# A change to a kernel

A Trainium2 kernel in raw Bass for eight cores. Each change is traced through the code before it is run; then its result is given, and at the end why.

## The inputs

From the reference program:

~~~python
D_MODEL = 1024
BATCH = 8
SEQ = 4096
DEPTH = 1
POOL_WIDTH = D_MODEL // 2
POOL_WINDOWS = (2, 4, 8, 16)
POOL_GROUPS = len(POOL_WINDOWS)
POOL_GROUP_DIM = POOL_WIDTH // POOL_GROUPS
HEAD_DIM = 64
ATTN_WIDTH = D_MODEL - POOL_WIDTH
ATTN_HEADS = ATTN_WIDTH // HEAD_DIM
MIX_WIDTH = POOL_WIDTH + ATTN_WIDTH
MOBA_BLOCK = 256
MOBA_TOPK = 3
Q_CHUNK = 128
ROPE_THETA = 10000.0
MEM_LEN = 256
XATTN_HEADS = 4
XATTN_HEAD_DIM = D_MODEL // XATTN_HEADS
D_FF = 2816
CONV_WIDTH = 3
EPS = 1e-6
def setup_inputs(seed: int = 0) -> dict:
    key = jax.random.key(seed)
    ks = jax.random.split(key, 24)
    f32 = jnp.float32
    def nrm(k, shape, scale):
        return jax.random.normal(k, shape, f32) * scale
    def gain(k, shape):
        return 1.0 + 0.1 * jax.random.normal(k, shape, f32)
    L = DEPTH
    return {
        'x': jax.random.normal(ks[0], (BATCH, SEQ, D_MODEL), f32),
        'mem': jax.random.normal(ks[1], (BATCH, MEM_LEN, D_MODEL), f32),
        'norm_mix_g': gain(ks[2], (L, D_MODEL)),
        'w_in': nrm(ks[3], (L, D_MODEL, POOL_WIDTH + 3 * ATTN_WIDTH), D_MODEL ** -0.5),
        'pool_w': nrm(ks[4], (L, POOL_GROUPS, POOL_GROUP_DIM, POOL_GROUP_DIM), POOL_GROUP_DIM ** -0.5),
        'pool_scale': gain(ks[5], (L, POOL_WIDTH)),
        'q_norm_g': gain(ks[6], (L, HEAD_DIM)),
        'k_norm_g': gain(ks[7], (L, HEAD_DIM)),
        'w_out': nrm(ks[8], (L, MIX_WIDTH, D_MODEL), MIX_WIDTH ** -0.5),
        'norm_xattn_g': gain(ks[9], (L, D_MODEL)),
        'norm_mem_g': gain(ks[10], (L, D_MODEL)),
        'w_xq': nrm(ks[11], (L, D_MODEL, D_MODEL), D_MODEL ** -0.5),
        'w_xkv': nrm(ks[12], (L, D_MODEL, 2 * D_MODEL), D_MODEL ** -0.5),
        'xq_norm_g': gain(ks[13], (L, XATTN_HEAD_DIM)),
        'xk_norm_g': gain(ks[14], (L, XATTN_HEAD_DIM)),
        'w_xo': nrm(ks[15], (L, D_MODEL, D_MODEL), D_MODEL ** -0.5),
        'norm_ffn_g': gain(ks[16], (L, D_MODEL)),
        'w_up': nrm(ks[17], (L, D_MODEL, 2 * D_FF), D_MODEL ** -0.5),
        'conv_w': nrm(ks[18], (L, CONV_WIDTH, 2 * D_FF), CONV_WIDTH ** -0.5),
        'conv_b': nrm(ks[19], (L, 2 * D_FF), 0.01),
        'w_down': nrm(ks[20], (L, D_FF, D_MODEL), D_FF ** -0.5),
    }
~~~

## The kernel

This version passes the check below. Parts that the changes do not touch are left out, as marked.

~~~python
from contextlib import ExitStack
import numpy as np
import concourse.bass as bass
import concourse.mybir as mybir
from concourse.bass_utils import run_bass_kernel_spmd
F32 = mybir.dt.float32
BF16 = mybir.dt.bfloat16
AF = mybir.ActivationFunctionType
ALU = mybir.AluOpType
P = 128
T = 512
NT = 8
S = 4096
D = 1024
KC = 8
DFF = 2816
NC = 22
# ... lines 18 to 21 left out
V_GMIX, V_GX, V_GMEM, V_GFFN, V_PSC, V_QG, V_KG, V_XQG, V_XKG, V_CW, V_CB, NV = 0, 8, 16, 24, 32, 36, 37, 38, 40, 42, 174, 218
C_ID, C_ONES, C_BONES, C_TRI, C_ROT, NCB = 0, 128, 256, 384, 512, 640
# ... lines 24 to 47 left out
def together(i):
    a = i + 1
    units = attention_units(a) if a < NT else []
    squares = list(range(KC)) if a + 1 < NT else []
# ... lines 52 to 73 left out
    for n, (e, k0, k1) in enumerate(pieces):
# ... lines 75 to 88 left out
        order.append(("mm", (e, k0, k1)))
# ... lines 90 to 116 left out
def build_program():
# ... lines 118 to 122 left out
    xT = din("xT", [D, S]).rearrange("(c p) t -> p c t", p=P)
    memT = din("memT", [D, 256]).rearrange("(c p) t -> p c t", p=P)
# ... lines 125 to 129 left out
    w_xkv = din("w_xkv", [8, P, 2048])
# ... lines 131 to 133 left out
    pool_w = din("pool_w", [4, P, P]).rearrange("g c d -> c g d")
# ... lines 135 to 137 left out
    cst_d = din("cst", [P, NCB])
    oneh_d = din("oneh", [16, S])
    invc_d = din("invc", [P, 64])
    yT = nc.dram_tensor("yT", [D, S], F32, kind="ExternalOutput").ap().rearrange("(c p) t -> p c t", p=P)
# ... lines 142 to 145 left out
    KR = sb("KR", [P, 2, S], BF16)
    XK = sb("XK", [P, 8, 256], BF16)
    XV = sb("XV", [P, 2, D], BF16)
    WR = sb("WR", [P, SLOTS, 2048], BF16)
    XT = sb("XT", [P, KC, T], F32)
    XS = sb("XS", [P, 4, T], F32)
    OST = sb("OST", [P, 2, T], F32)
    HT = sb("HT", [P, KC, T], BF16)
    HT1 = sb("HT1", [P, KC, T], BF16)
    QTA = sb("QTA", [P, 8, T], BF16)
    MIX = sb("MIX", [P, 8, T], BF16)
    PT = sb("PT", [P, 4, T], BF16)
    R_N = sb("R_N", [P, T], F32)
    R_1 = sb("R_1", [P, T], F32)
    SQX = sb("SQX", [P, 2, T], BF16)
    SCR = sb("SCR", [P, 11744], F32)
    CB = sb("CB", [P, NCB], BF16)
    VEC = sb("VEC", [P, NV], F32)
    PW = sb("PW", [P, 4, P], BF16)
# ... lines 165 to 169 left out
    BB = sb("BB", [P, 320], BF16)
# ... lines 171 to 178 left out
    ACTT = bf(0, NC * T).rearrange("p (c t) -> p c t", c=NC)
# ... lines 180 to 189 left out
    XQ = bf(0, 4096).rearrange("p (c t) -> p c t", c=8)
    XO = bf(2048, 4096).rearrange("p (c t) -> p c t", c=8)
    R2x = [f32(4096 + 512 * j, 512) for j in range(2)]
    RDEN = f32(5120, 512)
    MTF = f32(0, 2048).rearrange("p (c t) -> p c t", c=8)
# ... lines 195 to 202 left out
    SQM = bf(10432, 1024).rearrange("p (s t) -> p s t", s=2)
    SQA = bf(10944, 1024).rearrange("p (s t) -> p s t", s=2)
    IDENT = CB[:, C_ID:C_ID + 128]
    ONES = CB[:, C_ONES:C_ONES + 128]
    BONES = CB[:, C_BONES:C_BONES + 128]
    TRI = CB[:, C_TRI:C_TRI + 128]
    ROTM = CB[:, C_ROT:C_ROT + 128]
    VEPS = EPSV[:, 0:1]
    DD = [nc.alloc_psum_tensor(f"dd{j}", [P, 1024], F32) for j in range(4)]
    PSB = [DD[k // 2][:, (k % 2) * 512:(k % 2 + 1) * 512] for k in range(8)]
    B_O, B_ROT, B_SQ = 4, 6, 7
    def vcol(c):
# ... lines 215 to 222 stand in the diff
    ld_k = [sem(f"ld_k{s}") for s in range(2)]
    ld_w = [sem(f"ld_w{s}") for s in range(SLOTS)]
    pe_sm, pe_mk, pe_mv, pe_s1, pe_qk, pe_sa, pe_rot, pe_gate, pe_v, pe_bias, pe_u, pe_pw, pe_s, pe_o = (
        sem(n) for n in ("pe_sm", "pe_mk", "pe_mv", "pe_s1", "pe_qk", "pe_sa", "pe_rot", "pe_gate", "pe_v", "pe_bias",
                         "pe_u", "pe_pw", "pe_s", "pe_o"))
    pe_wo, pe_ss, pe_xq, pe_sx, pe_xs, pe_xd, pe_xo, pe_xw, pe_up, pe_dn = (
        sem(n) for n in ("pe_wo", "pe_ss", "pe_xq", "pe_sx", "pe_xs", "pe_xd", "pe_xo", "pe_xw", "pe_up", "pe_dn"))
    a_sm, a_rm, a_s1, a_rn1, a_sa, a_r2, a_xsb, a_v, a_bias, a_pt = (
        sem(n) for n in ("a_sm", "a_rm", "a_s1", "a_rn1", "a_sa", "a_r2", "a_xsb", "a_v", "a_bias", "a_pt"))
    a_ss, a_rn, a_sx, a_xr2, a_xpt, a_rden, a_conv, a_tanh = (
        sem(n) for n in ("a_ss", "a_rn", "a_sx", "a_xr2", "a_xpt", "a_rden", "a_conv", "a_tanh"))
    v_init, v_mh, v_mk, v_mv, v_ht1, v_t1, v_t2, v_fin, v_km, v_g, v_bb, v_pl, v_end, v_mix, a_end = (
        sem(n) for n in ("v_init", "v_mh", "v_mk", "v_mv", "v_ht1", "v_t1", "v_t2", "v_fin", "v_km", "v_g", "v_bb",
                         "v_pl", "v_end", "v_mix", "a_end"))
    v_xadd, v_ht, v_xqd, v_xod, v_empty, v_act, v_own = (
        sem(n) for n in ("v_xadd", "v_ht", "v_xqd", "v_xod", "v_empty", "v_act", "v_own"))
    g_add, g_sum, g_mul, g_own = (sem(n) for n in ("g_add", "g_sum", "g_mul", "g_own"))
    loads, first = [], {}
# ... lines 241 to 248 stand in the diff
            for j in range(4):
                weight(("out", i, j), w_out[j], pe_wo, 8 * i + 2 * j + 2)
# ... lines 251 to 261 stand in the diff
        for kind, g in ring_entries(i):
            if kind == "u":
                weight(("u", a, g), w_u[g], pe_u, 4 * a + g + 1)
            if kind == "gate":
                weight(("up", i, g), w_up[g], pe_up, 44 * i + 2 * g + 2)
            if kind == "down":
                for half in range(2):
                    weight(("down", i, 2 * g + half), w_dn[2 * g + half], pe_dn, 16 * i + 2 * g + half + 1)
    def w_slot(n):
        cols = loads[n][0].shape[1]
        return WR[:, n % SLOTS, 0:cols]
    def mask_no(a):
# ... lines 274 to 287 stand in the diff
            sp.dma_start(out=COS, in_=cosT_d[:, a * T:(a + 1) * T]).then_inc(ld_cos, 16)
            sp.dma_start(out=SIN, in_=sinT_d[:, a * T:(a + 1) * T]).then_inc(ld_sin, 16)
        def keys(a, h):
# ... lines 291 to 298 stand in the diff
                if a:
# ... lines 300 to 307 stand in the diff
                                 in_=KN[:, n, :]).then_inc(st_k, 16)
# ... lines 309 to 325 stand in the diff
                    kind, h, kt = units[m]
                    if kind == "single" and kt == 4 * a + 3 and h < 6:
                        sp.wait_ge(pe_s, UNIT0[a] + m + 1)
                        keys(a, h + 2)
                elif what == "square":
                    stage(a + 1, m + 4)
                elif what == "empty" and entries[m][0] == "down":
                    oc = entries[m][1]
                    sp.wait_ge(v_empty, ENTRY0[i] + m + 1)
                    if i + 1 < NT:
                        residual(i + 1, oc)
                    sp.dma_start(out=yT[:, oc, i * T:(i + 1) * T], in_=OST[:, oc % 2, :]).then_inc(st_y[oc % 2], 16)
# ... lines 338 to 347 stand in the diff
            own_n[0] += 1
        def own_wait():
            pool.wait_ge(g_own, own_n[0])
        def load(n):
            if n >= len(loads):
# ... lines 353 to 357 left out
        def refill(*key):
            load(first[key] + SLOTS)
# ... lines 360 to 362 left out
        def middle(i):
            a, main, ahead = i + 1, i >= 0, i + 1 < NT
            if main:
                for j in range(4):
                    refill("out", i, j)
            for n in range(4):
                if ahead:
                    refill("qk", a, n)
                    if n == 2:
                        rope_add(a, 0)
            if ahead:
                rope_add(a, 1)
# ... lines 375 to 380 stand in the diff
            if ahead:
                rope_add(a, 6)
# ... lines 383 to 388 stand in the diff
        def sums(i, g, s):
            a = i + 1
            if s == 0:
                pool.wait_ge(v_empty, ENTRY0[i] + ring_entries(i).index(("u", g)) + 1)
                own(pool.tensor_copy(UB[:, 0:16], UH[:, g, :]))
                own_wait()
            elif s == 1:
                own(pool.tensor_copy(UH[:, g, :], UB[:, 512:528]))
            else:
# ... lines 398 to 402 left out
                    own_wait()
                ins = pool.tensor_tensor(dst[:, lo:528], src[:, lo:528], src[:, lo - sh:528 - sh], op=ALU.add)
                if n == g:
                    ins.then_inc(g_sum, 1)
                else:
# ... lines 408 to 415 stand in the diff
            _, entries, order = together(i)
            for what, m in order:
                if what == "empty":
                    kind, g = entries[m]
                    if kind == "u":
                        refill("u", a, g)
                    elif kind == "val":
                        refill("up", i, g)
                    elif kind == "down":
                        refill("down", i, 2 * g)
                        refill("down", i, 2 * g + 1)
                elif what == "gated":
                    pool.wait_ge(v_empty, ENTRY0[i] + entries.index(("val", m)) + 1)
                    pool.tensor_tensor(VL[m % 2], GA[m % 2], VL[m % 2], op=ALU.mult).then_inc(g_mul, 1)
# ... lines 430 to 436 stand in the diff
            return w_slot(n).rearrange("p (k n) -> p k n", n=128 if key[0] in ("u", "qk", "down") else 256)
        def project(bank, wt, cc, src, k0=0, k1=KC, cols=T):
            for k in range(k0, k1):
# ... lines 440 to 473 stand in the diff
        def added_squares(n, oc, bank):
            pe.wait_ge(a_ss, n + oc + 1)
            pe.matmul(PSB[bank], ONES, SQM[:, oc % 2, :], start=(oc == 0), stop=(oc == 7)).then_inc(pe_ss, 1)
        def qk_project(a, n):
            wt = weights("qk", a, n)
# ... lines 479 to 481 left out
            elif n == 1:
                pe.wait_ge(v_empty, ENTRY0[a - 1])
            else:
                pe.wait_ge(v_t1, 8 * a + n - 1)
            project(4 + n % 2, wt, 0, HT1).then_inc(pe_qk, 1)
        def qk_squares(a, n, main):
            pe.wait_ge(a_sa, 8 * a + n + 1)
            if n == 0:
# ... lines 490 to 495 stand in the diff
        def qk_rotate(a, n):
            pe.wait_ge(a_xsb, 8 * a + n + 1)
            if n:
                pe.wait_ge(v_t2, 8 * a + n)
            pe.matmul(PSB[B_ROT], ROTM, XSB[:, n % 2, :], start=True, stop=True).then_inc(pe_rot, 1)
        def values(a, g, wt):
# ... lines 502 to 506 left out
            for k in range(KC):
                mm = pe.matmul(PSB[4 + g % 2][:, 0:256], HT1[:, k, s * 128:(s + 1) * 128], wt[:, k, :], start=(k == 0),
                               stop=(k == KC - 1))
            mm.then_inc(pe_v, 1)
        def gates(a):
            pe.wait_ge(v_km, a + 1)
            for s in range(4):
                for h in range(8):
                    mm = pe.matmul(PSB[B_ROT][:, s * 128 + h * 16:s * 128 + (h + 1) * 16],
                                   QTA[0:64, h, s * 128:(s + 1) * 128], KM[0:64, h, :], start=True, stop=True)
                mm.then_inc(pe_gate, 1)
        def masks(a, b, main):
            m = mask_no(a)
            pe.wait_ge(v_bb, 4 * m + b // 2 + 1)
            if b == 0:
                pe.wait_ge(a_v, 8 * a + 8)
                if not main:
                    pe.wait_ge(a_r2, 16 * a + 16)
            if b >= 2:
                pe.wait_ge(a_bias, 8 * m + b - 1)
            for hl in range(4):
                h = 4 * (b % 2) + hl
                mm = pe.matmul(PSB[(5, 7)[b % 2]][0:80, hl * 128:(hl + 1) * 128], BB[:, 128 * ((b // 2) % 2) + 16 * h:128 * ((b // 2) % 2) + 16 * h + 80], IDENT,
                               start=True, stop=True)
            mm.then_inc(pe_bias, 1)
        def out_project(i, oc):
# ... lines 533 to 538 left out
            project(oc % 3, weights("out", i, oc // 2) if oc % 2 == 0 else
                    w_slot(first["out", i, oc // 2]).rearrange("p (k n) -> p k n", n=256), oc % 2, MIX).then_inc(pe_wo, 1)
        def xq_project(i, hd):
            wt = weights("xq", i, hd)
            if hd >= 2:
                pe.wait_ge(v_xqd, 8 * i + 2 * (hd - 2) + 2)
            for dc in range(2):
                for k in range(KC):
                    if hd == 0 and dc == 0:
                        pe.wait_ge(v_ht, 16 * i + k + 1)
                    mm = pe.matmul(PSB[2 * (hd % 2) + dc], wt[:, k, dc * 128:(dc + 1) * 128], HT[:, k, :], start=(k == 0),
                                   stop=(k == KC - 1))
                mm.then_inc(pe_xq, 1)
        def xq_squares(i, hd, ahead):
            if ahead:
                pe.wait_ge(a_r2, 16 * (i + 1) + 2 * hd + 7)
            elif hd:
                pe.wait_ge(a_xr2, 8 * i + 2 * hd - 1)
            for dc in range(2):
                pe.wait_ge(a_sx, 8 * i + 2 * hd + dc + 1)
                pe.matmul(PSB[B_SQ], ONES, SQX[:, dc, :], start=(dc == 0), stop=(dc == 1)).then_inc(pe_sx, 1)
        def cross_scores(i, hd):
# ... lines 561 to 563 left out
            for mt in range(2):
                for dc in range(2):
                    mm = pe.matmul(PSB[mt], XK[:, hd * 2 + dc, mt * 128:(mt + 1) * 128], XQ[:, hd * 2 + dc, :],
                                   start=(dc == 0), stop=(dc == 1))
                mm.then_inc(pe_xs, 1)
        def cross_values(i, hd, ahead):
            pe.wait_ge(a_xpt, 8 * i + 2 * hd + 2)
            if hd == 0:
                pe.wait_ge(v_xqd, 8 * i + 8)
                if ahead:
                    pe.wait_ge(a_r2, 16 * (i + 1) + 15)
# ... lines 575 to 578 left out
            for mt in range(2):
                mm = pe.matmul(PSB[2], ONES, PT[:, (2 * hd + mt) % 4, :], start=(mt == 0), stop=(mt == 1))
            mm.then_inc(pe_xd, 1)
            for dch in range(2):
                if hd:
                    pe.wait_ge(v_xod, 8 * i + 2 * hd - 1 + dch)
                for mt in range(2):
                    mm = pe.matmul(PSB[(3, 7)[dch]], XV[:, mt, (hd * 2 + dch) * 128:(hd * 2 + dch + 1) * 128],
                                   PT[:, (2 * hd + mt) % 4, :], start=(mt == 0), stop=(mt == 1))
                mm.then_inc(pe_xo, 1)
        def xo_project(i, oc):
            if oc >= 3:
                pe.wait_ge(v_xadd, 16 * i + 8 + oc - 2)
            wt = weights("xo", i, oc // 2) if oc % 2 == 0 else w_slot(first["xo", i, oc // 2]).rearrange(
                "p (k n) -> p k n", n=256)
            for k in range(KC):
                if oc == 0:
                    pe.wait_ge(v_xod, 8 * i + k + 1)
                mm = pe.matmul(PSB[oc % 3], wt[:, k, (oc % 2) * 128:(oc % 2 + 1) * 128], XO[:, k, :], start=(k == 0),
                               stop=(k == KC - 1))
            mm.then_inc(pe_xw, 1)
        def middle(i):
            a, main, ahead = i + 1, i >= 0, i + 1 < NT
            if main:
                for oc in range(8):
# ... lines 604 to 609 stand in the diff
                added_squares(16 * i, 6, 3)
                added_squares(16 * i, 7, 3)
            if ahead:
                qk_project(a, 1)
                qk_squares(a, 0, main)
                qk_rotate(a, 0)
                qk_project(a, 2)
                qk_squares(a, 1, main)
                qk_project(a, 3)
                qk_rotate(a, 1)
                qk_squares(a, 2, main)
# ... lines 621 to 632 stand in the diff
                qk_rotate(a, 6)
                wt = weights("v", a, 0)
                values(a, 0, wt)
                values(a, 1, wt)
                qk_squares(a, 7, main)
            if main:
                cross_scores(i, 1)
            if ahead:
                qk_rotate(a, 7)
                values(a, 2, wt)
                values(a, 3, wt)
# ... lines 644 to 646 left out
            if ahead:
                wt = weights("v", a, 1)
                values(a, 4, wt)
                values(a, 5, wt)
            if main:
                cross_values(i, 1, ahead)
                cross_scores(i, 3)
            if ahead:
                values(a, 6, wt)
            if main:
# ... lines 657 to 662 stand in the diff
                    xo_project(i, oc)
                    if ahead and a >= 2:
                        if oc == 1:
                            gates(a)
                        if oc >= 4:
# ... lines 668 to 673 left out
        def stretch(i):
# ... lines 675 to 678 left out
            if a < NT:
# ... lines 680 to 684 left out
                else:
                    pe.wait_ge(a_r2, 16 * (a + 1))
            for what, m in order:
                if main and not squared and not (what == "mm" and entries[m[0]][0] == "u"):
# ... lines 689 to 691 left out
                if what == "scores":
# ... lines 693 to 700 left out
                    if kind == "pair":
                        for e in range(2):
                            mm = pe.matmul(sd[:, e * T:(e + 1) * T], KR[0:80, h % 2, (kt + e) * 128:(kt + e + 1) * 128],
                                           QTA[0:80, h, :], start=True, stop=True)
                        mm.then_inc(pe_s, 1)
                    else:
                        q0 = 128 * (kt - 4 * a)
                        pe.matmul(sd[:, q0:T], KR[0:80, h % 2, kt * 128:(kt + 1) * 128], QTA[0:80, h, q0:T], start=True,
                                  stop=False)
                        pe.matmul(sd[:, q0:q0 + 128], IDENT, TRI, start=False, stop=True).then_inc(pe_s, 1)
                elif what == "values":
# ... lines 712 to 720 left out
                    if kind == "pair":
                        for e in range(2):
                            mm = pe.matmul(PSB[B_O], values_and_ones(kt + e, h), PT3[m % 3][:, e * T:(e + 1) * T],
                                           start=(kt + e == 0), stop=False)
                        mm.then_inc(pe_o, 1)
# ... lines 726 to 729 left out
                elif what == "square":
# ... lines 731 to 734 left out
                elif what == "mm":
# ... lines 736 to 740 left out
                    if kind == "u":
                        if k0 == 0:
                            weights("u", a, g)
                        wt = w_slot(first["u", a, g]).rearrange("p (k n) -> p k n", n=128)
                        mm = project(bank, wt, 0, HT1, k0, k1)
                        if k1 == KC:
                            mm.then_inc(pe_u, 1)
                    elif kind == "pw":
                        pe.wait_ge(v_pl, 4 * a + g + 1)
                        pe.matmul(PSB[bank], PW[:, g, :], PL, start=True, stop=True).then_inc(pe_pw, 1)
                    elif kind == "down":
                        for k in range(k0, k1):
                            if k % 11 == 0:
                                wt = weights("down", i, 2 * g + k // 11)
                            else:
                                wt = w_slot(first["down", i, 2 * g + k // 11]).rearrange("p (k n) -> p k n", n=128)
                            if g == 0 and k >= 18:
                                pe.wait_ge(v_act, NC * i + k + 1)
                            elif g == 0 and k == 0:
                                pe.wait_ge(v_act, NC * i + 18)
                            mm = pe.matmul(PSB[bank], wt[:, k % 11, :], ACTT[:, k, :], start=(k == 0), stop=(k == NC - 1))
                            if k % 11 == 10:
                                mm.then_inc(pe_dn, 1)
                    else:
                        if k0 == 0 and kind == "gate":
                            weights("up", i, g)
                        wt = w_slot(first["up", i, g]).rearrange("p (k n) -> p k n", n=256)
                        cc = 0 if kind == "gate" else 1
                        if kind == "gate" and g == 0:
                            for k in range(k0, k1):
                                pe.wait_ge(v_ht, 16 * i + 8 + k + 1)
                                mm = project(bank, wt, cc, HT, k, k + 1)
                        else:
# ... lines 774 to 784 stand in the diff
        act.wait_ge(v_init, 1)
        def inverse_root(dst, acc, mean_of, done, count):
# ... lines 787 to 817 stand in the diff
                act.wait_ge(pe_ss, n + oc - 1)
            act.activation(SQM[:, oc % 2, :], XT[:, oc, :], AF.Square).then_inc(a_ss, 1)
        def norm(i, which, bank):
            act.wait_ge(pe_ss, 16 * i + 8 * which + 8)
            act.wait_ge(v_ht, 16 * i + 8 * which)
            inverse_root(R_N[:], PSB[bank], float(D), a_rn, 4 * i + 2 * which)
        def qk(a, n):
# ... lines 825 to 828 left out
            act.activation(SQA[:, n % 2, :], PSB[4 + n % 2], AF.Square).then_inc(a_sa, 1)
            act.activation(XSB[:, n % 2, :], PSB[4 + n % 2], AF.Copy, scale=vcol(V_KG if n < 4 else V_QG)).then_inc(a_xsb, 1)
        def qk_root(a, n):
# ... lines 832 to 834 left out
            inverse_root(R2s[n % 2], PSB[B_SQ], 64.0, a_r2, 16 * a + 2 * n)
# ... lines 836 to 846 left out
        def xq_squares(i, hd):
            for dc in range(2):
                act.wait_ge(pe_xq, 8 * i + 2 * hd + dc + 1)
                if hd:
                    act.wait_ge(pe_sx, 8 * i + 2 * (hd - 1) + dc + 1)
                elif i + 1 < NT:
                    act.wait_ge(pe_s1, 8 * (i + 2))
                act.activation(SQX[:, dc, :], PSB[2 * (hd % 2) + dc], AF.Square).then_inc(a_sx, 1)
        def xq_root(i, hd):
# ... lines 856 to 858 left out
            inverse_root(R2x[hd % 2], PSB[B_SQ], 256.0, a_xr2, 8 * i + 2 * hd)
        def cross_scores(i, hd):
            for mt in range(2):
                n = 2 * hd + mt
# ... lines 863 to 865 left out
                act.activation(PT[:, n % 4, :], PSB[mt], AF.Exp, scale=1.0 / 16.0).then_inc(a_xpt, 1)
# ... lines 867 to 873 left out
        def middle(i):
            a, main, ahead = i + 1, i >= 0, i + 1 < NT
            if ahead:
                act.wait_ge(pe_s1, 8 * (a + 1))
                if a:
                    act.wait_ge(v_ht1, 8 * a)
                inverse_root(R_1[:], PSB[B_O], float(D), a_rn1, 2 * a)
# ... lines 881 to 886 stand in the diff
                    act.wait_ge(v_act, NC * i)
                qk(a, 0)
            if main:
                norm(i, 0, 3)
# ... lines 891 to 893 left out
                qk(a, 2)
                qk_root(a, 1)
                qk(a, 3)
                qk_root(a, 2)
# ... lines 898 to 908 stand in the diff
                values(a, 0)
                values(a, 1)
                qk_root(a, 7)
            if main:
# ... lines 913 to 941 left out
        def stretch(i):
# ... lines 943 to 947 left out
            for what, m in order:
# ... lines 949 to 956 left out
                elif what == "square":
                    first_norm(a + 1, m)
                elif what == "end":
# ... lines 960 to 964 left out
                elif what == "empty" and entries[m][0] in ("gate", "val"):
# ... lines 966 to 973 left out
                    act.activation(dst, pp, AF.Identity, bias=vcol(V_CB + ch), scale=vcol(V_CW + ch * 3 + 2))
                    act.activation(ZZ[:, ch, :], pp[:, T - 2:T], AF.Copy).then_inc(a_conv, 1)
                elif what == "gated":
                    act.wait_ge(v_empty, ENTRY0[i] + entries.index(("gate", m)) + 1)
# ... lines 978 to 984 stand in the diff
            middle(i)
            stretch(i)
    def dve_program(dve):
        own_n = [0]
# ... lines 989 to 993 left out
        dve.wait_ge(ld_sp, 16)
# ... lines 995 to 997 left out
        dve.memset(UH[:].rearrange("p a b -> p (a b)"), 0.0)
        dve.memset(ZC[:].rearrange("p a b -> p (a b)"), 0.0)
        dve.memset(BB[:], 0.0)
        dve.tensor_scalar(VEC[:, V_CW + 66:V_CW + 132], VEC[:, V_CW + 66:V_CW + 132], 0.5, None, op0=ALU.mult)
# ... lines 1002 to 1031 stand in the diff
                if c == 0:
                    dve.wait_ge(a_rn, 4 * i + 2 * which + 2)
                dve.scalar_tensor_tensor(HT[:, c, :], XT[:, c, :], vcol((V_GFFN if which else V_GX) + c), R_N[:],
                                         op0=ALU.mult, op1=ALU.mult).then_inc(v_ht, 1)
        def add(i, which, oc):
            if which == 0:
                dve.wait_ge(ld_x[oc], 16 * (i + 1))
            dve.wait_ge(pe_xw if which else pe_wo, 8 * i + oc + 1)
            dve.tensor_tensor(XT[:, oc, :], PSB[oc % 3], XT[:, oc, :], op=ALU.add).then_inc(v_xadd, 1)
        def t1(a, n):
            if n == 0:
                dve.wait_ge(ld_cos, 16 * (a + 1))
                dve.wait_ge(ld_sin, 16 * (a + 1))
# ... lines 1045 to 1047 left out
            dve.scalar_tensor_tensor(T1s[n % 2], PSB[4 + n % 2], vcol(V_KG if n < 4 else V_QG), COS, op0=ALU.mult,
                                     op1=ALU.mult).then_inc(v_t1, 1)
        def t2(a, n):
            dve.wait_ge(pe_rot, 8 * a + n + 1)
            dve.tensor_tensor(T2s[n % 2], PSB[B_ROT], SIN, op=ALU.mult).then_inc(v_t2, 1)
        def fin(a, n):
            T1, R2 = T1s[n % 2], R2s[n % 2]
            dve.wait_ge(g_add, 8 * a + n + 1)
            dve.wait_ge(a_r2, 16 * a + 2 * n + 2)
            if n == 0 and a:
                dve.wait_ge(st_k, 64 * a)
            if n == 4 and a:
                dve.wait_ge(pe_s, UNIT0[a])
            for par in range(2):
                if n < 4:
                    x, z = 256 * par, 256 * par + 256
                    last = dve.scalar_tensor_tensor(KN[:, n, x:z], T1[:, x:z], 1.0, R2[:, x:z], op0=ALU.mult, op1=ALU.mult,
                                                    accum_out=KMF[:, n, par:par + 1])
                else:
                    h, lo, hi = 2 * (n % 4) + par, 64 * par, 64 * par + 64
                    last = dve.tensor_tensor(QTA[0:64, h, :], T1[lo:hi, :], R2[lo:hi, :], op=ALU.mult)
# ... lines 1069 to 1095 left out
        def xqd(i, hd):
            dve.wait_ge(a_xr2, 8 * i + 2 * hd + 2)
            for dc in range(2):
                dve.scalar_tensor_tensor(XQ[:, 2 * hd + dc, :], PSB[2 * (hd % 2) + dc], vcol(V_XQG + dc), R2x[hd % 2],
                                         op0=ALU.mult, op1=ALU.mult).then_inc(v_xqd, 1)
        def xod(i, hd):
            dve.wait_ge(a_rden, 8 * i + 2 * hd + 2)
            if hd == 0 and i + 1 < NT:
                dve.wait_ge(st_k, 64 * (i + 2))
            for dch in range(2):
                dve.wait_ge(pe_xo, 8 * i + 2 * hd + dch + 1)
                dve.tensor_tensor(XO[:, 2 * hd + dch, :], PSB[(3, 7)[dch]], RDEN, op=ALU.mult).then_inc(v_xod, 1)
        def middle(i):
            a, main, ahead = i + 1, i >= 0, i + 1 < NT
            for c in range(KC):
# ... lines 1111 to 1114 left out
            if not ahead:
                norm(i, 0, range(8))
                for hd in range(4):
                    xqd(i, hd)
                for hd in range(4):
                    xod(i, hd)
                for oc in range(8):
# ... lines 1122 to 1127 stand in the diff
            t1(a, 1)
            t2(a, 0)
            if main:
                norm(i, 0, (2, 3))
            fin(a, 0)
# ... lines 1133 to 1135 left out
            t2(a, 1)
            fin(a, 1)
            t1(a, 3)
            t2(a, 2)
            fin(a, 2)
# ... lines 1141 to 1146 stand in the diff
                if hd == 0:
# ... lines 1148 to 1153 stand in the diff
                for oc in range(8):
                    add(i, 1, oc)
                    if a >= 2 and 1 <= oc < 5:
                        masks(a, oc - 1)
                norm(i, 1, range(8))
        def stretch(i):
# ... lines 1160 to 1162 left out
            def emptied(e):
# ... lines 1164 to 1171 left out
                elif kind == "pw":
# ... lines 1173 to 1175 left out
                    dve.tensor_scalar(MIX[:, g, :], pp, vcol(V_PSC + g), None, op0=ALU.mult).then_inc(v_empty, 1)
                elif kind == "down":
# ... lines 1178 to 1180 left out
                    dve.tensor_tensor(OST[:, g % 2, :], pp, XT[:, g, :], op=ALU.add).then_inc(v_empty, 1)
                else:
# ... lines 1183 to 1186 left out
                    own(dve.scalar_tensor_tensor(A[:, 1:T], pp[:, 0:T - 1], vcol(V_CW + ch * 3 + 1), A[:, 1:T], op0=ALU.mult,
                                                 op1=ALU.add))
                    own_wait()
                    own(dve.scalar_tensor_tensor(A[:, 2:T], pp[:, 0:T - 2], vcol(V_CW + ch * 3), A[:, 2:T], op0=ALU.mult,
# ... lines 1191 to 1194 left out
            def carry():
                cw = VEC[:, V_CW:V_CW + 132].rearrange("p (c j) -> p c j", j=3)
                dve.wait_ge(v_empty, e0 + entries.index(("val", NC - 1)) + 1)
                own(dve.tensor_tensor(ZT[:, 0, :], ZZ[:, :, 0], cw[:, :, 0], op=ALU.mult))
                own(dve.tensor_tensor(ZT[:, 1, :], ZZ[:, :, 1], cw[:, :, 1], op=ALU.mult))
                own_wait()
                own(dve.tensor_tensor(ZC[:, :, 0], ZT[:, 0, :], ZT[:, 1, :], op=ALU.add))
                own(dve.tensor_tensor(ZC[:, :, 1], ZZ[:, :, 1], cw[:, :, 0], op=ALU.mult))
                own_wait()
            def pooled(g):
# ... lines 1205 to 1209 left out
                last = dve.scalar_tensor_tensor(PL, src[:, 16:528], 1.0 / w, UB[:, 16:528], op0=ALU.mult, op1=ALU.subtract)
                if a == 0:
                    own(last)
                    if g == 0:
                        dve.wait_ge(ld_sp, 32)
                    own(dve.tensor_tensor(TMP16, src[:, 16:32], INVC[:, g * 16:(g + 1) * 16], op=ALU.mult))
# ... lines 1216 to 1218 left out
            for what, m in order:
                if what == "empty":
                    emptied(m)
                elif what == "act":
                    dve.wait_ge(a_tanh, NC * i + m + 1)
                    dve.wait_ge(g_mul, NC * i + m + 1)
                    dve.scalar_tensor_tensor(ACTT[:, m, :], TH, 1.0, VL[m % 2], op0=ALU.add,
                                             op1=ALU.mult).then_inc(v_act, 1)
                elif what == "pooled":
                    pooled(m)
                elif what == "end":
# ... lines 1230 to 1234 left out
                elif what == "rec":
                    x, z = 256 * (m % 2), 256 * (m % 2) + 256
                    if m % 2 == 0:
                        dve.wait_ge(a_end, 8 * a + m + 2)
                    own(dve.reciprocal(DN[:, x:z], DN[:, x:z]))
                elif what == "mix":
# ... lines 1241 to 1247 stand in the diff
    sp_program(nc.sync)
    pool_program(nc.gpsimd)
    pe_program(nc.tensor)
    act_program(nc.scalar)
    dve_program(nc.vector)
# ... lines 1253 to 1288 left out
def kernel(x, mem, norm_mix_g, w_in, pool_w, pool_scale, q_norm_g, k_norm_g, w_out,
           norm_xattn_g, norm_mem_g, w_xq, w_xkv, xq_norm_g, xk_norm_g, w_xo,
# ... lines 1291 to 1296 left out
    vecs[:, V_GMIX:V_GMIX + 8] = f(norm_mix_g)[0].reshape(8, P).T
# ... lines 1298 to 1304 left out
    vecs[:, V_XKG:V_XKG + 2] = f(xk_norm_g)[0].reshape(2, P).T
# ... lines 1306 to 1311 left out
    wup = f(w_up)[0].reshape(D, 2, NC, P).transpose(0, 2, 1, 3).reshape(D, 2 * DFF)
# ... lines 1313 to 1316 left out
    shared = {
        "w_v": slabs(f(w_in)[0][:, 1536:]), "w_u": thin(f(w_in)[0][:, 0:512]),
        "w_qk": thin(np.concatenate([f(w_in)[0][:, 1024:1536], f(w_in)[0][:, 512:1024]], axis=1)), "w_out": slabs(f(w_out)[0]), "w_xq": slabs(f(w_xq)[0]), "w_xkv": slabs(f(w_xkv)[0]),
        "w_xo": slabs(f(w_xo)[0]), "w_up": slabs(wup), "w_dn": wdn, "pool_w": f(pool_w)[0], "vecs": vecs, "cosT": cosT, "sinT": sinT,
# ... lines 1321 to 1323 left out
    for b in range(B):
        m = dict(shared)
        m["xT"] = np.ascontiguousarray(x[b].T)
        m["memT"] = np.ascontiguousarray(mem[b].T)
# ... lines 1328 to 1331 left out
~~~

## The check

Each version is built for the chip and then run in the instruction-level simulator with its race detector on. The run must end, and the outputs must be finite and agree with the reference within bounds. A version can fail by a data race, a semaphore race, a deadlock, NaN or inf, wrong values, a read of memory that it has not written, or a refusal by the build. The simulator fills memory that was never written with NaN and refuses most reads of bytes that still belong to an earlier tile.

## Change 1, to the kernel above

~~~diff
--- before.py
+++ after.py
@@ -215,8 +215,8 @@
         return VEC[:, c:c + 1]
     def sem(name):
         return es.enter_context(nc.semaphore(name))
-    ld_sp, ld_pool, ld_mem, ld_cos, ld_sin, st_k = (
-        sem(n) for n in ("ld_sp", "ld_pool", "ld_mem", "ld_cos", "ld_sin", "st_k"))
+    ld_sp, ld_cb, ld_pool, ld_mem, ld_cos, ld_sin, st_k = (
+        sem(n) for n in ("ld_sp", "ld_cb", "ld_pool", "ld_mem", "ld_cos", "ld_sin", "st_k"))
     ld_x = [sem(f"ld_x{c}") for c in range(KC)]
     st_y = [sem(f"st_y{s}") for s in range(2)]
     ld_xs = [sem(f"ld_xs{s}") for s in range(4)]
@@ -241,8 +241,6 @@
     def weight(key, src, done, count):
         first[key] = len(loads)
         loads.append((src, done, count))
-    for j in range(8):
-        weight(("xkv", j), w_xkv[j], *((pe_mk, 2 * j + 2) if j < 4 else (pe_mv, 2 * (j - 4) + 2)))
     for i in range(-1, NT):
         a = i + 1
         if i >= 0:
@@ -251,11 +249,16 @@
         for n in range(8):
             if i >= 0 and n >= 4:
                 weight(("xq", i, n - 4), w_xq[n - 4], pe_xq, 8 * i + 2 * (n - 4) + 2)
+            if i < 0 and n >= 4:
+                weight(("xkv", n - 4), w_xkv[n - 4], pe_mk, 2 * (n - 4) + 2)
             if a < NT:
                 weight(("qk", a, n), w_qk[n], pe_qk, 8 * a + n + 1)
         if a < NT:
             for j in range(2):
                 weight(("v", a, j), w_v[j], pe_v, 8 * a + 4 * j + 4)
+        if i < 0:
+            for j in range(4):
+                weight(("xkv", 4 + j), w_xkv[4 + j], pe_mv, 2 * j + 2)
         if i >= 0:
             for j in range(4):
                 weight(("xo", i, j), w_xo[j], pe_xw, 8 * i + 2 * j + 2)
@@ -274,14 +277,13 @@
         return max(a - 2, 0)
     def sp_program(sp):
         sp.dma_start(out=VEC[:], in_=vecs_d).then_inc(ld_sp, 16)
-        sp.dma_start(out=MTF, in_=memT).then_inc(ld_mem, 16)
         def stage(a, n):
             if n >= 4:
                 if n < 12:
                     sp.wait_ge(a_s1, 8 * a + n - 3)
                 else:
                     sp.wait_ge(v_ht1, 8 * a + n - 11)
-            elif a:
+            elif a > 1:
                 sp.wait_ge(v_ht1, 8 * (a - 1) + 5 + n)
             sp.dma_start(out=XS[:, n % 4, :], in_=xT[:, n % 8, a * T:(a + 1) * T]).then_inc(ld_xs[n % 4], 16)
         def rope(a):
@@ -291,8 +293,9 @@
             sp.dma_start(out=KR[0:64, h % 2, 0:(a + 1) * T], in_=keys_d[h, :, 0:(a + 1) * T]).then_inc(ld_k[h % 2], 16)
         def residual(i, oc):
             sp.dma_start(out=XT[:, oc, :], in_=xT[:, oc, i * T:(i + 1) * T]).then_inc(ld_x[oc], 16)
-        for n in range(12):
-            stage(0, n)
+        for oc in range(8):
+            residual(0, oc)
+        sp.dma_start(out=MTF, in_=memT).then_inc(ld_mem, 16)
         for i in range(-1, NT):
             a = i + 1
             if a < NT:
@@ -300,8 +303,9 @@
                     sp.wait_ge(v_pl, 4 * a)
                     sp.wait_ge(v_mix, 4 * a)
                 rope(a)
-                for n in range(12, 16):
-                    stage(a, n)
+                if a:
+                    for n in range(12, 16):
+                        stage(a, n)
                 for n in range(4):
                     sp.wait_ge(v_fin, 8 * a + n + 1)
                     sp.dma_start(out=keys_d[2 * n:2 * n + 2, :, a * T:(a + 1) * T].rearrange("h d t -> (h d) t"),
@@ -309,17 +313,14 @@
                 sp.wait_ge(st_k, 64 * (a + 1))
                 if a:
                     sp.wait_ge(pe_s, UNIT0[a])
-                else:
+                keys(a, 0)
+                keys(a, 1)
+                if a == 0:
                     sp.wait_ge(v_fin, 8)
                     sp.dma_start(out=INVC, in_=invc_d).then_inc(ld_sp, 16)
-                keys(a, 0)
-                keys(a, 1)
             if a + 1 < NT:
                 for n in range(4):
                     stage(a + 1, n)
-            if i < 0:
-                for oc in range(8):
-                    residual(0, oc)
             units, entries, order = together(i)
             for what, m in order:
                 if what == "scores":
@@ -338,10 +339,7 @@
         for s in range(2):
             sp.wait_ge(st_y[s], 16 * 4 * NT)
     def pool_program(pool):
-        pool.dma_start(out=CB[:], in_=cst_d).then_inc(ld_pool, 16)
-        pool.dma_start(out=PW[:], in_=pool_w).then_inc(ld_pool, 16)
-        for s in range(2):
-            pool.dma_start(out=KR[64:80, s, :], in_=oneh_d).then_inc(ld_pool, 16)
+        pool.dma_start(out=CB[:], in_=cst_d).then_inc(ld_cb, 16)
         own_n = [0]
         def own(ins):
             ins.then_inc(g_own, 1)
@@ -375,6 +373,8 @@
             for n in range(4, 8):
                 if main:
                     refill("xq", i, n - 4)
+                else:
+                    refill("xkv", n - 4)
                 if ahead:
                     rope_add(a, n - 2)
                     refill("qk", a, n)
@@ -383,6 +383,9 @@
                 refill("v", a, 0)
                 rope_add(a, 7)
                 refill("v", a, 1)
+            if not main:
+                for j in range(4):
+                    refill("xkv", 4 + j)
             if main:
                 for j in range(4):
                     refill("xo", i, j)
@@ -408,8 +411,9 @@
                     own(ins)
         for n in range(SLOTS):
             load(n)
-        for j in range(8):
-            refill("xkv", j)
+        pool.dma_start(out=PW[:], in_=pool_w).then_inc(ld_pool, 16)
+        for s in range(2):
+            pool.dma_start(out=KR[64:80, s, :], in_=oneh_d).then_inc(ld_pool, 16)
         for i in range(-1, NT):
             a = i + 1
             middle(i)
@@ -430,7 +434,7 @@
                 elif what == "sum":
                     sums(i, *m)
     def pe_program(pe):
-        pe.wait_ge(ld_pool, 16 * 4)
+        pe.wait_ge(ld_cb, 16)
         def weights(*key):
             n = first[key]
             pe.wait_ge(ld_w[n % SLOTS], 16 * (n // SLOTS + 1))
@@ -440,34 +444,33 @@
                 mm = pe.matmul(PSB[bank][:, 0:cols], wt[:, k, cc * 128:(cc + 1) * 128], src[:, k, 0:cols],
                                start=(k == 0), stop=(k == KC - 1))
             return mm
-        def memory():
+        def memory_squares():
             for c in range(KC):
                 pe.wait_ge(a_sm, c + 1)
-                pe.matmul(PSB[7][:, 0:256], ONES, SQM[:, c % 2, 0:256], start=(c == 0), stop=(c == 7)).then_inc(pe_sm, 1)
-            for j in range(4):
-                wt = weights("xkv", j)
-                if j == 0:
-                    pe.wait_ge(v_mh, 8)
-                if j >= 2:
-                    pe.wait_ge(v_mk, 2 * (j - 2) + 2)
-                for dc in range(2):
-                    project(3 * (j % 2) + dc, wt, dc, HT, cols=256).then_inc(pe_mk, 1)
-                for dc in range(2):
-                    pe.wait_ge(a_sm, 8 + 2 * j + dc + 1)
-                    pe.matmul(PSB[3 * (j % 2) + 2][:, 0:256], ONES, SQM[:, dc, 0:256], start=(dc == 0),
-                              stop=(dc == 1)).then_inc(pe_sm, 1)
+                pe.matmul(PSB[3][:, 0:256], ONES, SQM[:, c % 2, 0:256], start=(c == 0), stop=(c == 7)).then_inc(pe_sm, 1)
+        def memory_keys(hd):
+            wt = weights("xkv", hd)
+            if hd == 0:
+                pe.wait_ge(v_mh, 8)
+            if hd >= 2:
+                pe.wait_ge(v_mk, 2 * (hd - 2) + 2)
+            for dc in range(2):
+                project(2 * (hd % 2) + dc, wt, dc, HT, cols=256).then_inc(pe_mk, 1)
+        def memory_key_squares(hd):
+            pe.wait_ge(a_r2, 2 * hd + 7)
+            for dc in range(2):
+                pe.wait_ge(a_sm, 8 + 2 * hd + dc + 1)
+                pe.matmul(PSB[B_SQ][:, 0:256], ONES, SQM[:, dc, 0:256], start=(dc == 0), stop=(dc == 1)).then_inc(pe_sm, 1)
+        def memory_values():
             pe.wait_ge(v_mk, 8)
-            for j in range(4):
-                wt = weights("xkv", 4 + j)
-                for mt in range(2):
-                    g = 2 * j + mt
-                    if g >= 7:
-                        pe.wait_ge(v_mv, g - 6)
-                    for k in range(KC):
-                        mm = pe.matmul(PSB[g % 7][:, 0:256], HT[:, k, mt * 128:(mt + 1) * 128], wt[:, k, :],
-                                       start=(k == 0), stop=(k == 7))
-                    mm.then_inc(pe_mv, 1)
-            pe.wait_ge(v_mv, 8)
+            for g in range(8):
+                wt = weights("xkv", 4 + g // 2) if g % 2 == 0 else wt
+                if g >= 4:
+                    pe.wait_ge(v_mv, g - 3)
+                for k in range(KC):
+                    mm = pe.matmul(PSB[g % 4][:, 0:256], HT[:, k, (g % 2) * 128:(g % 2 + 1) * 128], wt[:, k, :],
+                                   start=(k == 0), stop=(k == 7))
+                mm.then_inc(pe_mv, 1)
         def first_norm(a, c):
             pe.wait_ge(a_s1, 8 * a + c + 1)
             pe.matmul(PSB[B_O], ONES, SQX[:, c % 2, :], start=(c == 0), stop=(c == 7)).then_inc(pe_s1, 1)
@@ -490,6 +493,8 @@
                 pe.wait_ge(v_empty, ENTRY0[a - 1])
             elif n >= 4 and main:
                 pe.wait_ge(a_xr2, 8 * (a - 1) + 2 * (n - 4) + 1)
+            elif n >= 4:
+                pe.wait_ge(a_rm, 2 * (n - 4) + 3)
             else:
                 pe.wait_ge(a_r2, 16 * a + 2 * n - 1)
             pe.matmul(PSB[B_SQ], BONES, SQA[:, n % 2, :], start=True, stop=True).then_inc(pe_sa, 1)
@@ -604,6 +609,8 @@
                     out_project(i, oc)
                     if oc >= 2:
                         added_squares(16 * i, oc - 2, 3)
+            if not main:
+                memory_squares()
             if ahead:
                 qk_project(a, 0)
             if main:
@@ -621,12 +628,16 @@
             for hd in range(4):
                 if main:
                     xq_project(i, hd)
+                else:
+                    memory_keys(hd)
                 if ahead:
                     qk_rotate(a, hd + 2)
                     qk_squares(a, hd + 3, main)
                     qk_project(a, hd + 4)
                 if main:
                     xq_squares(i, hd, ahead)
+                else:
+                    memory_key_squares(hd)
             if main:
                 cross_scores(i, 0)
             if ahead:
@@ -657,6 +668,8 @@
                 cross_values(i, 2, ahead)
             if ahead:
                 values(a, 7, wt)
+            if not main:
+                memory_values()
             if main:
                 cross_values(i, 3, ahead)
                 for oc in range(8):
@@ -774,11 +787,13 @@
                             mm = project(bank, wt, cc, HT, k0, k1)
                         if k1 == KC:
                             mm.then_inc(pe_up, 1)
-        memory()
         for c in range(KC):
             first_norm(0, c)
         for i in range(-1, NT):
             middle(i)
+            if i < 0:
+                pe.wait_ge(ld_pool, 16 * 3)
+                pe.wait_ge(v_mv, 8)
             stretch(i)
     def act_program(act):
         act.wait_ge(ld_sp, 16)
@@ -787,31 +802,35 @@
             act.activation(dst, acc, AF.Ln, bias=VEPS, scale=1.0 / mean_of).then_inc(done, 1)
             act.wait_ge(done, count + 1)
             act.activation(dst, dst, AF.Exp, scale=-0.5).then_inc(done, 1)
-        def memory():
+        def memory_norm():
             act.wait_ge(ld_mem, 16)
             for c in range(KC):
                 if c >= 2:
                     act.wait_ge(pe_sm, c - 1)
                 act.activation(SQM[:, c % 2, 0:256], MTF[:, c, :], AF.Square).then_inc(a_sm, 1)
             act.wait_ge(pe_sm, 8)
-            inverse_root(R_N[:, 0:256], PSB[7][:, 0:256], float(D), a_rm, 0)
-            for j in range(4):
-                for dc in range(2):
-                    act.wait_ge(pe_mk, 2 * j + dc + 1)
-                    if j:
-                        act.wait_ge(pe_sm, 8 + 2 * (j - 1) + dc + 1)
-                    act.activation(SQM[:, dc, 0:256], PSB[3 * (j % 2) + dc][:, 0:256], AF.Square).then_inc(a_sm, 1)
-                act.wait_ge(pe_sm, 8 + 2 * j + 2)
-                act.wait_ge(v_mk, 2 * j) if j else act.wait_ge(v_mh, 8)
-                inverse_root(R2x[0][:, 0:256], PSB[3 * (j % 2) + 2][:, 0:256], 256.0, a_rm, 2 * j + 2)
+            inverse_root(R_N[:, 0:256], PSB[3][:, 0:256], float(D), a_rm, 0)
+        def memory_key_squares(hd):
+            for dc in range(2):
+                act.wait_ge(pe_mk, 2 * hd + dc + 1)
+                if hd:
+                    act.wait_ge(pe_sm, 8 + 2 * (hd - 1) + dc + 1)
+                act.activation(SQM[:, dc, 0:256], PSB[2 * (hd % 2) + dc][:, 0:256], AF.Square).then_inc(a_sm, 1)
+        def memory_root(hd):
+            act.wait_ge(pe_sm, 8 + 2 * hd + 2)
+            if hd >= 2:
+                act.wait_ge(v_mk, 2 * (hd - 2) + 2)
+            inverse_root(R2x[hd % 2][:, 0:256], PSB[B_SQ][:, 0:256], 256.0, a_rm, 2 * hd + 2)
         def first_norm(a, c):
-            L = 16 * a + c
-            act.wait_ge(ld_xs[c % 4], 16 * (L // 4 + 1))
+            if a:
+                act.wait_ge(ld_xs[c % 4], 16 * ((16 * (a - 1) + c) // 4 + 1))
+            else:
+                act.wait_ge(ld_x[c], 16)
             if c >= 2:
                 act.wait_ge(pe_s1, 8 * a + c - 1)
             elif a >= 2:
                 act.wait_ge(pe_sx, 8 * (a - 1))
-            act.activation(SQX[:, c % 2, :], XS[:, c % 4, :], AF.Square).then_inc(a_s1, 1)
+            act.activation(SQX[:, c % 2, :], XS[:, c % 4, :] if a else XT[:, c, :], AF.Square).then_inc(a_s1, 1)
         def added_squares(i, n, oc):
             act.wait_ge(v_xadd, n + oc + 1)
             if n + oc >= 2:
@@ -881,6 +900,8 @@
             if main:
                 for oc in range(8):
                     added_squares(i, 16 * i, oc)
+            else:
+                memory_norm()
             if ahead:
                 if main:
                     act.wait_ge(v_pl, 4 * a)
@@ -898,11 +919,15 @@
             for hd in range(4):
                 if main:
                     xq_squares(i, hd)
+                else:
+                    memory_key_squares(hd)
                 if ahead:
                     qk_root(a, hd + 3)
                     qk(a, hd + 4)
                 if main:
                     xq_root(i, hd)
+                else:
+                    memory_root(hd)
             if main:
                 cross_scores(i, 0)
             if ahead:
@@ -978,7 +1003,6 @@
                     if m:
                         act.wait_ge(v_act, NC * i + m)
                     act.activation(TH, GA[m % 2], AF.Tanh, scale=0.5).then_inc(a_tanh, 1)
-        memory()
         for c in range(KC):
             first_norm(0, c)
         for i in range(-1, NT):
@@ -1002,30 +1026,28 @@
         dve.tensor_scalar(VEC[:, V_CB + 22:V_CB + 44], VEC[:, V_CB + 22:V_CB + 44], 0.5, None, op0=ALU.mult)
         dve.memset(EPSV[:], EPS).then_inc(v_init, 1)
         dve.wait_ge(v_init, 1)
-        def memory():
-            dve.wait_ge(ld_mem, 16)
+        def memory_norm():
             dve.wait_ge(a_rm, 2)
             for c in range(KC):
                 dve.scalar_tensor_tensor(HT[:, c, 0:256], MTF[:, c, :], vcol(V_GMEM + c), R_N[:, 0:256], op0=ALU.mult,
                                          op1=ALU.mult).then_inc(v_mh, 1)
-            for j in range(4):
-                dve.wait_ge(a_rm, 2 * j + 4)
-                for dc in range(2):
-                    dve.scalar_tensor_tensor(XK[:, 2 * j + dc, :], PSB[3 * (j % 2) + dc][:, 0:256], vcol(V_XKG + dc),
-                                             R2x[0][:, 0:256], op0=ALU.mult, op1=ALU.mult).then_inc(v_mk, 1)
-            for j in range(4):
-                for mt in range(2):
-                    g = 2 * j + mt
-                    dve.wait_ge(pe_mv, g + 1)
-                    dve.tensor_copy(XV[:, mt, j * 256:(j + 1) * 256], PSB[g % 7][:, 0:256]).then_inc(v_mv, 1)
+        def memory_keys(hd):
+            dve.wait_ge(a_rm, 2 * hd + 4)
+            for dc in range(2):
+                dve.scalar_tensor_tensor(XK[:, 2 * hd + dc, :], PSB[2 * (hd % 2) + dc][:, 0:256], vcol(V_XKG + dc),
+                                         R2x[hd % 2][:, 0:256], op0=ALU.mult, op1=ALU.mult).then_inc(v_mk, 1)
+        def memory_values():
+            for g in range(8):
+                dve.wait_ge(pe_mv, g + 1)
+                dve.tensor_copy(XV[:, g % 2, (g // 2) * 256:(g // 2 + 1) * 256], PSB[g % 4][:, 0:256]).then_inc(v_mv, 1)
         def first_norm(a, c):
-            L = 16 * a + 8 + c
             if c == 0:
                 dve.wait_ge(a_rn1, 2 * a + 2)
                 if a:
                     dve.wait_ge(pe_u, 4 * a)
-            dve.wait_ge(ld_xs[c % 4], 16 * (L // 4 + 1))
-            dve.scalar_tensor_tensor(HT1[:, c, :], XS[:, c % 4, :], vcol(V_GMIX + c), R_1[:], op0=ALU.mult,
+            if a:
+                dve.wait_ge(ld_xs[c % 4], 16 * ((16 * (a - 1) + 8 + c) // 4 + 1))
+            dve.scalar_tensor_tensor(HT1[:, c, :], XS[:, c % 4, :] if a else XT[:, c, :], vcol(V_GMIX + c), R_1[:], op0=ALU.mult,
                                      op1=ALU.mult).then_inc(v_ht1, 1)
         def norm(i, which, chunks):
             for c in chunks:
@@ -1122,6 +1144,8 @@
                     add(i, 1, oc)
                 norm(i, 1, range(8))
                 return
+            if not main:
+                memory_norm()
             t1(a, 0)
             if main:
                 norm(i, 0, (0, 1))
@@ -1141,6 +1165,8 @@
             for hd in range(4):
                 if main:
                     xqd(i, hd)
+                else:
+                    memory_keys(hd)
                 t1(a, hd + 4)
                 t2(a, hd + 3)
                 fin(a, hd + 3)
@@ -1148,6 +1174,8 @@
                     key_means(a)
             t2(a, 7)
             fin(a, 7)
+            if not main:
+                memory_values()
             if main:
                 for hd in range(4):
                     xod(i, hd)
@@ -1241,7 +1269,6 @@
                     own_wait()
                     dve.wait_ge(v_end, 8 * a + 2 * m + 2)
                     dve.tensor_tensor(MIX[:, 4 + m, :], OC, DN, op=ALU.mult).then_inc(v_mix, 1)
-        memory()
         for i in range(-1, NT):
             middle(i)
             stretch(i)
~~~

### Trace

1. The hunks, in order.
- New semaphore `ld_cb`.
- The `xkv` weights leave the head of `loads`: `xkv` 0..3 now sit between `qk` 3..7 of the first tile, and 4..7 after `v`.
- SP: the MTF load moves behind eight `residual(0, oc)` loads. `stage(0, n)` disappears, INVC moves behind `keys`, and `stage(1, 0..3)` loses its wait.
- Pool: CB counts on `ld_cb`; PW and KR[64:80] follow the first weight loads. The `xkv` refills move into `middle`.
- PE: `memory` splits into squares (bank 3), keys (banks 0 to 3), key squares (`B_SQ`, bank 7) and values (banks 0 to 3), all inside `middle(-1)`. `qk_squares` gets an `a_rm` wait, and `ld_pool` is awaited before `stretch(-1)`.
- ACT and DVE: the matching split. `first_norm(0, c)` reads XT, `ld_xs` counts are shifted by 16, and R2x alternates.

2. Weight ring. The new list for i = -1 begins with qk0..qk3, xkv0, qk4, xkv1, qk5, xkv2, qk6, xkv3, qk7, v0, v1, xkv4..7, numbers 0 to 17. PE takes qk0..qk3 first. Its head loop then takes `memory_keys(hd)` and `qk_project(a, hd + 4)`, giving xkv0, qk4, ..., qk7, followed by v0, v1 and xkv4..7. Pool refills in exactly that order. Release counts: `pe_mk` rises twice per head, so xkv2 is free at 6 = 2*2+2; `pe_mv` rises twice per slab, so xkv7 is free at 8. These match.

3. Can Pool block on an `xkv` refill while PE needs a `rope_add` behind it? `refill("xkv", 0)` waits for `pe_mk` 2. `memory_keys(0)` needs `v_mh` 8, which DVE produces before `t1(a, 0)`. PE reaches it after `qk_rotate(1)`, which needs `v_t2` 1; that too comes ahead of any rope sum beyond 0 and 1. `refill("xkv", 2)` needs `memory_keys(2)`, which waits for `v_mk` 2. DVE `memory_keys(0)` follows `fin(a, 2)`, which needs `rope_add(2)`, and Pool issues that right after `refill("xkv", 0)`. No cycle here.

4. Start-up order. ACT: eight squares from XT, then `pe_s1` 8, R_1, then `memory_norm`. PE: eight `first_norm`, then `memory_squares`, then `qk_project(a, 0)`. DVE: `first_norm`, then `memory_norm`, which waits for `a_rm` 2. ACT squares c = 0 and 1 run free, and c = 7 waits for `pe_sm` 6; PE matches with `a_sm` c+1. After `pe_sm` 8 the Ln reads bank 3. No loop among the three.

5. XT as first input. `residual(0, oc)` fills it with `ld_x[oc]` 16, and ACT waits `act.wait_ge(ld_x[c], 16)`. DVE has no load wait for a = 0. Is its read ordered? It waits for `a_rn1` 2, which follows `pe_s1` 8, hence all eight `a_s1` and all eight ACT waits. The first rewrite is `add(0, 0, oc)` on DVE, after `pe_wo`, long after ACT's read was consumed. `ld_x` 16 there is still right, since the later `residual(0)` was removed. Ordered.

6. XS counts. For a = 1, `first_norm` c = 0 asks 16*(0//4+1) = 16, c = 7 asks 32. DVE c = 0 asks (8//4+1)*16 = 48, and c = 7 asks 64. `stage(1, n)` gives four increments per slot, n = 0, 4, 8, 12 on slot 0. For a = 2, c = 0: (16//4+1)*16 = 80, the fifth load. `stage(1, 0..3)` unwaited is the first write of XS; `stage(2, 0)` still waits for `v_ht1` 13, c = 4 of tile 1, the last reader of slot 0. Closed.

7. Banks 0 to 3. `memory_keys(1)` overwrites bank 3 (2*1+1), where ACT read the sum of squares. PE has passed `v_mh` 8 by then, and DVE had waited for `a_rm` 2, after that Ln. For hd = 2, banks 0 and 1 again: `v_mk` 2 covers DVE's read of head 0, and that read waited for `a_rm` 4, after ACT's squares of both halves. `memory_values` waits for `v_mk` 8, then `v_mv` g-3 for g >= 4: g = 4 reuses bank 0 after copy 0 (`v_mv` 1), g = 7 needs 4. Before `stretch(-1)` PE waits for `v_mv` 8. No collision.

8. Bank 7 alternates between `qk_squares` and `memory_key_squares`. After `qk_squares(3)`, head 0 waits for `a_r2` 7 = 2*3+1, the Ln of root 3. `qk_squares(4)` waits for `a_rm` 3: two from the norm plus the Ln of `memory_root(0)`. Head 3 waits for `a_r2` 13, root 6; `qk_squares(7)` waits for `a_rm` 9, the Ln of `memory_root(3)` (count 8+1). The Exp that follows touches only R2x. Each switch waits for the exact PSUM read.

9. Does the head loop deadlock? ACT: key squares hd, `qk_root(hd+3)`, `qk(hd+4)`, `memory_root(hd)`. PE: keys hd, rotate hd+2, squares hd+3, project hd+4, key squares hd. `qk_project(4)` waits for `v_t1` 3, i.e. `t1(2)`, ahead of DVE's `memory_keys(0)`. `memory_keys(0)` needs `a_rm` 4, from `memory_root(0)`, whose `pe_sm` 10 needs `a_r2` 7 and `a_sm` 10, both earlier on ACT. At hd = 3, `memory_keys(3)` waits for `v_mk` 4, head 1 of DVE, after `t1(4)`, `t2(3)`, `fin(3)`; these need `pe_qk` 5, `pe_rot` 4 and `rope_add(3)`. `rope_add(3)` follows the xkv1 refill, whose `pe_mk` 4 precedes `memory_keys(2)`. No cycle.

10. SQM, R2x, R_N, HT. Key squares of head 0 reuse SQM after ACT's own `pe_sm` 8; head hd waits for 8+2(hd-1)+dc+1. `added_squares(0, ...)` starts after ACT passed `pe_sm` 16. R2x[0] for hd = 2 waits for `v_mk` 2. The next R_N write needs `pe_ss` 8, derived from `v_xadd`, after DVE's `memory_norm`. HT is next written by DVE after it saw `pe_mv` 8. Ordered.

11. SCR overlap. MTF occupies words 0 to 2048, the same as XQ; COS must be disjoint from XQ because `t1(a, 4)` reads it after `xqd(i, 0)` writes XQ. R2x sits at 4096, the place where the passing middle runs its own roots beside R2s. SQM (10432 to 10944) is newly live beside T1s, T2s and R2s of later n; the lines placing those are left out, so nothing printed shows an overlap.

12. Constants and loads. PE waits for `ld_cb` before ONES, BONES, ROTM. PW and KR[64:80] are first used in `stretch`, after `ld_pool` 48, three DMAs. KR[0:64] loads concern other partitions. INVC still follows `v_fin` 8; by then DVE has finished `memory_keys(3)` and only PSUM copies to XV remain. DVE's dropped `ld_mem` wait is covered by `a_rm` 2, which follows ACT's own wait.

13. Values: g = 2j+mt writes XV[:, mt, j*256...] from HT columns mt*128, with `wt` renewed at even g; the old mapping is kept. XK keeps head 2*hd+dc and the same gain. All operands are SBUF or PSUM forms of the same kind as before, on PE, ACT and DVE.

14. Forecast: no fault appears in the printed lines. The riskiest new access is bank 7 shared by rotary and memory norms; `pe.wait_ge(a_r2, 2 * hd + 7)` and `pe.wait_ge(a_rm, 2 * (n - 4) + 3)` close it. What remains is the unseen placement in SCR. A pass is expected.

Verdict before the run: it passes the check (chance of passing: 88 in 100).

### Result

The version passed the check.

## Why change 1 passed

A near version failed with a data race:

~~~text
PsumBankConflict: PSUM bank conflict (core 0): PE WRITE(dd0) and the earlier DVE READ(dd0) both use PSUM bank 0, partitions 0-31, and nothing orders them: the earlier instruction is DVE instruction #72 and engine PE is only synchronized with DVE instructions through #71.
Prior Instruction I-23873 : DVE TensorCopy out=[dt.bfloat16@XV_set+512:[[2048, 128], [1, 256]]] in=[dt.float32@dd0_set:[[1024, 128], [1, 256]]]  update:S[v_mv]++1
[cut]
~~~

From that version to this one:

~~~diff
--- before.py
+++ after.py
@@ -794,4 +794,5 @@
             if i < 0:
                 pe.wait_ge(ld_pool, 16 * 3)
+                pe.wait_ge(v_mv, 8)
             stretch(i)
     def act_program(act):
~~~

The easiest place to break is the hand-over of banks 0 to 3 from `memory_values` to `stretch(-1)`. DVE copies from `PSB[g % 4]`, so g = 4 to 7 read banks 0 to 3 a second time. Inside the PE loop `pe.wait_ge(v_mv, g - 3)` asks at most for 4, at g = 7, which covers copies g = 0 to 3 only. The added `pe.wait_ge(v_mv, 8)` covers the last four.

The near version lacks just that line. Its message fits: `XV_set+512`, counted in elements, with input `dd0` from its start is the copy of g = 4 (slab 2, bank 0). PE is synchronized through DVE #71, likely copy g = 3, the one that brings `v_mv` to 4. The conflicting PE write to `dd0` is likely in `stretch(-1)`; the printed part of the message does not name its line.

The kernel before the change had the same wait at the end of its `memory`. The deciding rule is in the code, the message and the Trainium skill's page on PSUM, which says that TensorE writing and VectorE reading one bank and quadrant at once collide. The near version on a chip: not run.

The trace in hindsight. The forecast was right. Step 7 decided it: it counts `v_mv` 1 for g = 4 and 4 for g = 7, and closes with "Before `stretch(-1)` PE waits for `v_mv` 8". Recounted, the waits and counts of steps 2, 6, 8, 9 and 10 agree with the code. No step that the verdict rests on was found false. Step 1 is loose where it says that `ld_xs` counts are shifted by 16: the load index falls by 16, so each `ld_xs` wait falls by 64, as the values in step 6 show.

Step 14 ranked bank 7 riskiest, while the near version broke at the hand-over. Step 11 rested on left-out placements in SCR, and step 3 on the left-out body of `load`. The pass settles both doubts for the simulator only.

To carry over. When a prologue that reuses PSUM banks is moved in front of another phase, check that the phase waits for the last evacuating copies: a reuse wait inside the loop covers only the earlier ones, here 4 of 8.
